# A change to a kernel

A Trainium2 kernel in raw Bass for eight cores. Each change is traced through the code before it is run; then its result is given, and at the end why.

## The inputs

From the reference program:

~~~python
D_MODEL = 1024
BATCH = 4
SEQ = 4096
DEPTH = 1
DEC_BATCH = 128
DEC_SEQ = 8
PAST_LEN = 2048
HEAD_DIM = 64
HEADS_PER_GROUP = 4
ATTN_GROUPS = ((128, 1), (512, 4), (2048, 16))
N_GROUPS = len(ATTN_GROUPS)
GROUP_WIDTH = HEADS_PER_GROUP * HEAD_DIM
WIN_STEPS = 128
BLOCK = WIN_STEPS
D_CONV = D_MODEL // 2
CONV_W = 3
D_FF = 4 * D_MODEL
ROPE_THETA = 10000.0
ALPHA = (2.0 * DEPTH) ** 0.25
BETA = (8.0 * DEPTH) ** -0.25
LN_EPS = 1e-5
ATTN_SCALE = HEAD_DIM ** -0.5
N_IN = 3 * D_CONV + 3 * N_GROUPS * GROUP_WIDTH + 2 * D_MODEL
def setup_inputs(seed: int = 0) -> dict:
    key = jax.random.key(seed)
    ks = jax.random.split(key, 20)
    f32 = jnp.float32
    def nrm(k, shape, scale):
        return jax.random.normal(k, shape, f32) * scale
    def kv_cache(k, window):
        return nrm(k, (DEPTH, DEC_BATCH, min(window, PAST_LEN), 2, HEADS_PER_GROUP, HEAD_DIM), 1.0)
    col_scale = jnp.concatenate(
        [jnp.ones((2 * D_CONV,), f32), jnp.full((D_CONV,), BETA, f32)]
        + [jnp.concatenate([jnp.ones((2 * GROUP_WIDTH,), f32), jnp.full((GROUP_WIDTH,), BETA, f32)]) for _ in range(N_GROUPS)]
        + [jnp.ones((2 * D_MODEL,), f32)])
    return {
        'x_prompt': nrm(ks[0], (BATCH, SEQ, D_MODEL), 1.0),
        'x_sample': nrm(ks[1], (DEC_BATCH, DEC_SEQ, D_MODEL), 1.0),
        'state_conv': nrm(ks[2], (DEPTH, DEC_BATCH, CONV_W - 1, D_CONV), 1.0),
        'cache_kv_w128': kv_cache(ks[3], ATTN_GROUPS[0][0]),
        'cache_kv_w512': kv_cache(ks[4], ATTN_GROUPS[1][0]),
        'cache_kv_w2048': kv_cache(ks[5], ATTN_GROUPS[2][0]),
        'w_in': nrm(ks[6], (DEPTH, D_MODEL, N_IN), D_MODEL ** -0.5) * col_scale,
        'b_gate': nrm(ks[7], (DEPTH, 2 * D_MODEL), 0.02),
        'conv_w': nrm(ks[8], (DEPTH, CONV_W, D_CONV), CONV_W ** -0.5),
        'w_conv_out': nrm(ks[9], (DEPTH, D_CONV, D_MODEL), BETA * D_CONV ** -0.5),
        'w_attn_out': nrm(ks[10], (DEPTH, GROUP_WIDTH, D_MODEL), BETA * GROUP_WIDTH ** -0.5),
        'w_o': nrm(ks[11], (DEPTH, D_MODEL, D_MODEL), BETA * D_MODEL ** -0.5),
        'ln1_g': 1.0 + nrm(ks[12], (DEPTH, D_MODEL), 0.02),
        'ln1_b': nrm(ks[13], (DEPTH, D_MODEL), 0.02),
        'w_up': nrm(ks[14], (DEPTH, D_MODEL, D_FF), BETA * D_MODEL ** -0.5),
        'w_down': nrm(ks[15], (DEPTH, D_FF, D_MODEL), BETA * D_FF ** -0.5),
        'ln2_g': 1.0 + nrm(ks[16], (DEPTH, D_MODEL), 0.02),
        'ln2_b': nrm(ks[17], (DEPTH, D_MODEL), 0.02),
    }
~~~

## The kernel

This version passes the check below. Parts that the changes do not touch are left out, as marked.

~~~python
import itertools
import numpy as np
from contextlib import ExitStack
import concourse.bass as bass
import concourse.mybir as mybir
from concourse.bass_utils import run_bass_kernel_spmd
F32 = mybir.dt.float32
BF16 = mybir.dt.bfloat16
ALU = mybir.AluOpType
AF = mybir.ActivationFunctionType
AX = mybir.AxisListType
NCORES = 8
D = 1024
KC = 8
TP = 2048
TS = 128
T = TP + TS
PF = 2048
NSEQ = 16
# ... lines 20 to 25 left out
BLOCKS = [(0, 512), (512, 512), (1024, 512), (1536, 512), (2048, 128)]
NB = len(BLOCKS)
def _sl(lo, n, step):
    return slice(lo, lo + (n - 1) * step + 1, step)
class Arena:
# ... lines 31 to 35 left out
    def alloc(self, dtype, *dims, high=False):
        n = 1
        for x in dims:
            n *= x
        nbytes = (n * (4 if dtype == F32 else 2) + 63) // 64 * 64
        cands = [i for i, (o, l) in enumerate(self.free_list) if l >= nbytes]
        assert cands, "SBUF: need %d, free=%s" % (nbytes, self.free_list)
        i = cands[-1] if high else cands[0]
        o, l = self.free_list[i]
        off = o + l - nbytes if high else o
        self.free_list[i] = (o, l - nbytes) if high else (o + nbytes, l - nbytes)
        self.free_list = [(a, b) for a, b in self.free_list if b > 0]
        ap = self.t[:, off // 4: off // 4 + nbytes // 4]
        if dtype != F32:
            ap = ap.bitcast(dtype)
        ap = ap[:, 0:n]
        if len(dims) == 2:
            ap = ap.rearrange("p (a b) -> p a b", a=dims[0])
        elif len(dims) == 3:
            ap = ap.rearrange("p (a b c) -> p a b c", a=dims[0], b=dims[1])
        elif len(dims) == 4:
            ap = ap.rearrange("p (a b c d) -> p a b c d", a=dims[0], b=dims[1], c=dims[2])
        self.spans[id(ap)] = (off, nbytes)
        self.kept.append(ap)
        return ap
    def free(self, *aps):
        for ap in aps:
            self.free_list.append(self.spans.pop(id(ap)))
        self.free_list.sort()
        out = []
        for o, l in self.free_list:
            if out and out[-1][0] + out[-1][1] == o:
                out[-1] = (out[-1][0], out[-1][1] + l)
            else:
                out.append((o, l))
        self.free_list = out
class Banks:
# ... lines 73 to 88 left out
    def end(self, key):
        return self.at[key][1]
    def free(self, key):
        return self.at[key][2]
def build_program():
# ... lines 94 to 102 left out
    wqk = din("wqk", [3, 128, 4 * KC * 128])
# ... lines 104 to 114 left out
    stc = din("stc", [128, 4 * 32])
    caches = [din("c128", [NSEQ, 128, 512]), din("c512", [NSEQ, 512, 512]), din("c2048", [NSEQ, 2048, 512])]
    tabs_d = din("tabs", [10, 128, 2 * 512])
    identf_d = din("identf", [128, 128])
    mk_d = din("mk", [128, 2 * 256])
    smk_d = din("smk", [128, 1536 + 4 * 512])
    kc_d = din("kc", [NSEQ, 128, 2 * 1664])
    vc_d = din("vc", [NSEQ, 128, 13 * 256])
    maskd_d = din("maskd", [128, 256])
# ... lines 124 to 130 left out
    kvs_o = [dout("kv128s", [NSEQ, 120, 512]), dout("kv512s", [NSEQ, 504, 512]), dout("kv2048s", [NSEQ, 2040, 512])]
    rows_d = [nc.dram_tensor("rows%d" % g, [TP, 264], F32, kind="Internal").ap() for g in range(2)]
    es = ExitStack()
    with es:
        ar = Arena(nc, es, 206 * 1024)
        psall = es.enter_context(nc.psum_tensor("ps", [128, 8 * 512], F32))
        ps = [psall[:, 512 * i:512 * (i + 1)] for i in range(8)]
# ... lines 138 to 145 stand in the diff
                     "d_wco d_wao d_wg0 d_wg1 sg mx gs "
                     "d_wo d_xf0 d_xf1 d_xf2 d_lnt wod bn sq rc ap gm bt xb x1e "
# ... lines 148 to 154 stand in the diff
        epsb = ar.alloc(F32, 1)
        mk = ar.alloc(BF16, 2, 256)
        xT = ar.alloc(BF16, KC, T)
        xpl2 = ar.alloc(BF16, KC, 2)
        qTs = [ar.alloc(BF16, 2, TS) for _ in range(3)]
        kTs = [ar.alloc(BF16, 2, TS) for _ in range(3)]
        Vs = [ar.alloc(BF16, 258) for _ in range(3)]
        qT = [ar.alloc(BF16, 2, TP)]
        kT = [ar.alloc(BF16, 2, TP)]
        Vm = [ar.alloc(BF16, 16, 4, 65)]
        kTp2, Vp2 = ar.alloc(BF16, 2, 2048), ar.alloc(BF16, 16, 4, 65)
        Pr = [ar.alloc(BF16, 2, 4, 256) for _ in range(2)]
        PTr = [ar.alloc(BF16, 8, 128) for _ in range(2)]
# ... lines 168 to 175 stand in the diff
        ok = [ar.alloc(F32, 2, 512) for _ in range(2)]
        rows = ar.alloc(F32, 6, 264)
# ... lines 178 to 195 stand in the diff
        ct = gt
# ... lines 197 to 201 left out
        ar.free(kTp2, Vp2, qT[0], kT[0], Vm[0], mx8, *Pr, *PTr)
        Ug = [ar.alloc(F32, 16, 264), ar.alloc(F32, 16, 264), U2]
        wts = ar.alloc(F32, 3, 16, 4)
# ... lines 205 to 214 stand in the diff
        gaS = ar.alloc(F32, 8, TS)
        Pall = ar.alloc(BF16, 2048)
        PT = ar.alloc(BF16, 16, 128)
        mxs = ar.alloc(F32, 2)
        tmpd = ar.alloc(F32, 4, 64)
        usum = ar.alloc(F32, 64)
# ... lines 221 to 229 stand in the diff
        wup_t, wdn_t = [ar.alloc(BF16, KC, 512)], [ar.alloc(BF16, 4, D)]
        Wo = ar.alloc(BF16, KC, D)
        xf = [ar.alloc(F32, D) for _ in range(3)]
        ar.free(Wc, Wa, tmpS, gaS, *wg_t, *gt)
        ar.free(xT, xpl2, yaT, ycT, mk, *qTs, *kTs, *Vs)
# ... lines 235 to 238 left out
        ar.free(Wo, *xf, *x1b)
        wup_t.append(ar.alloc(BF16, KC, 512))
# ... lines 241 to 253 left out
        for bi in range(4):
            fill += prev_items(2, bi)
        fill += prev_items(1, 0)
        for bi in range(NB):
            fill += proj_items(1, bi)
        for bi in range(NB):
            fill += proj_items(2, bi)
        fill += [("v", 2, p) for p in range(8)]
        conv = []
# ... lines 263 to 276 left out
        SEQ = list(head)
        def gap(src, us_):
            while src and us_ > 0:
                x = src.pop(0)
                SEQ.append(x)
                us_ -= cost(x)
            return us_
        def unit_steps(U, src, per):
            debt = 0.0
            steps = [("S", U, 0)], [("E", U, 0), ("S", U, 1)], [("E", U, 1)], []
            if U > 0:
                steps[1].append(("T", U - 1, 0))
                steps[2].append(("O", U - 1, 0))
                steps[2].append(("T", U - 1, 1))
                steps[3].append(("O", U - 1, 1))
            for st in steps:
                SEQ.extend(st)
                debt = gap(src, per / 4 + debt)
        total = sum(cost(x) for x in fill)
# ... lines 296 to 310 stand in the diff
                at.setdefault(min(j + 4, len(SEQ) - 1), []).append(("kc", x[1], x[2]))
        SEQ = [y for j, x in enumerate(SEQ) for y in [x] + at.get(j, [])]
        j = max(j for j, x in enumerate(SEQ) if x[0] == "vp") + 1
        SEQ.insert(j, ("mb",))
        ROPE, VE, KCN, TABN, VOUT, KSLOT = {}, {}, {}, {}, {}, {}
# ... lines 316 to 320 left out
        for x in SEQ:
# ... lines 322 to 356 left out
            elif x[0] == "cB":
                B.add(x, pbank(), "bs", NB * x[1] + x[2] + 1)
            elif x[0] == "ya":
# ... lines 360 to 362 left out
        N_ROPE, N_VE, N_KC = len(ROPE), ve_n, len(KCN)
        GS = []
        for f in range(8):
# ... lines 366 to 372 stand in the diff
                    GS.append(("ss", 4 * bt + (0, 1, 3, 5).index(j)))
                if bt < 4 and j == 6:
                    GS.append(("tp", bt))
                if j == 1 and 0 < bt <= 4:
                    GS.append(("sy", bt - 1))
        GS += [("gx", f) for f in range(8)]
        gbanks = itertools.cycle((4, 6, 7))
        MXN, SGN = {}, {}
        mx_n = sg_n = 0
        for x in GS:
# ... lines 383 to 413 left out
        B.turn = 0
        FM = []
# ... lines 416 to 428 left out
        for bi, (t0, n) in enumerate(BLOCKS):
# ... lines 430 to 433 left out
        WOD, UPN, DNN = {}, {}, {}
# ... lines 435 to 448 left out
        for x, k in UPN.items():
# ... lines 450 to 452 left out
        for g in range(3):
            W = WIN[g]
            step = min(W - 8, 512)
            for n in range(NSEQ):
# ... lines 457 to 468 stand in the diff
            for x in SEQ:
                if x[0] in ("qk", "pk"):
                    pe_keys(x)
                elif x[0] in ("v", "vp"):
# ... lines 473 to 477 left out
                elif x[0] == "O":
# ... lines 479 to 494 left out
        def pe_prev_ready(g, bi):
            if g == 2:
                pe.wait_ge(S["d_xp%d" % (bi % 2)], 16 * (bi // 2 + 1))
            else:
                pe.wait_ge(S["d_xq"], 16)
# ... lines 500 to 506 stand in the diff
                for hf in range(2):
                    proj(x + (hf,), w[:, 2 * x[3] + hf], xT, slice(t0, t0 + n), n)
            else:
# ... lines 510 to 512 left out
                for hf in range(2):
                    proj(x + (hf,), w[:, 2 + hf], src, slice(c0, c0 + n), n)
        def pe_values(x):
# ... lines 516 to 518 left out
            pe.wait_ge(S["d_wv%d" % W_SLOT[g]], 16 * W_USE[g])
            bank_free(x)
            tiles = []
            if kind == "v" and p == 8:
                pe.wait_ge(S["d_xm4"], 16)
# ... lines 524 to 625 left out
        def pe_sample_scores(n):
# ... lines 627 to 637 left out
            rw = slice(32 * nl, 32 * nl + 32)
# ... lines 639 to 658 left out
        def pe_sample_pv(bt):
            pe.wait_ge(S["spa"], bt + 1)
            pe.wait_ge(S["spd"], bt + 1)
            if bt == 0:
                pe.wait_ge(S["ve"], N_VE)
            for nl in range(4):
# ... lines 665 to 671 left out
                for u in range(16):
                    m = pe.matmul(ps[5][32 * nl:32 * nl + 32, 0:257], PT[:, u, 32 * nl:32 * nl + 32], Vc[nl][:, u, 0:257] if u < 13 else Vs[u - 13][:, 0:257],
                                  start=(u == 0), stop=(u == 15), tile_position=(0, 32 * nl))
# ... lines 675 to 685 stand in the diff
                elif x[0] == "tp":
                    pe_sample_tp(x[1])
                elif x[0] == "pv":
# ... lines 689 to 694 stand in the diff
                        pe.wait_ge(S["yae"], 16)
# ... lines 696 to 699 left out
                else:
                    _, f, bi = x
                    t0, n = BLOCKS[bi]
                    fs = slice(f * 128, (f + 1) * 128)
# ... lines 704 to 771 left out
        def act_program():
            for x in SEQ:
# ... lines 774 to 781 left out
                elif x[0] == "T" and x[2] == 0:
                    U = x[1]
                    act.wait_ge(S["mm"], B.end(x))
                    if U > 0:
                        act.wait_ge(S["mm"], B.end(("O", U - 1, 0)))
                    act.copy(PTr[0], ps[4].bitcast(BF16).rearrange("p (a b) -> p a b", a=8)).then_inc(S["pta"], 1)
                elif x[0] == "O" and x[2] == 1:
                    U = x[1]
                    act.wait_ge(S["mm"], B.end(x))
                    act.copy(row_tile(U, 1)[:, 0:260], ps[5][:, 0:260]).then_inc(S["uoa"], 1)
                elif x[0] in ("c0", "cH", "cC", "cB"):
                    act_conv(x)
                elif x[0] == "yw":
                    act.wait_ge(S["yw"], 5)
# ... lines 796 to 801 stand in the diff
            act_gates()
            act_out()
        def row_tile(U, t):
            if U >= 16:
                return U2[:, 2 * (U % 8) + t, :]
            return rows[:, 2 * (U % 3) + t, :]
        def row_pair(U):
            if U >= 16:
                return U2[:, 2 * (U % 8):2 * (U % 8) + 2, :]
            return rows[:, 2 * (U % 3):2 * (U % 3) + 2, :]
        def act_keys(x):
            r = ROPE[x]
            n = BLOCKS[x[2]][1] if x[0] == "qk" else min(512, 128 * DIL[x[1]])
            if r >= 2:
                act.wait_ge(S["rope"], 4 * (r - 2) + 4)
            for hf in range(2):
                act.wait_ge(S["mm"], B.end(x + (hf,)))
                act.copy(rz[r % 2][:, hf, 0:n], ps[B.bank(x + (hf,))][:, 0:n]).then_inc(S["rz"], 1)
        def act_values(x):
# ... lines 821 to 823 left out
            if kind == "v" and p == 8:
                if g == 0:
                    act.wait_ge(S["cinit"], 7)
                act.copy(Vs[g][:, 0:256], bank[:, 0:256]).then_inc(S["ve"], 1)
                nt = 1
            elif kind == "v":
                if g == 2 and p == 0:
                    act.wait_ge(S["mm"], B.end(("O", 7, 1)))
# ... lines 832 to 835 left out
                act.copy(Vm[g % 2][:, 2 * p:2 * p + 2, :, 0:64], bank.rearrange("p (v h e) -> p v h e", v=2, h=4)).then_inc(S["ve"], 1)
                nt = 2
            else:
                nt = min(2, DIL[g])
                act.copy(Vp[g][:, nt * p:nt * p + nt, :, 0:64], bank[:, 0:256 * nt].rearrange("p (v h e) -> p v h e", v=nt, h=4)).then_inc(S["ve"], 1)
            if x in VOUT:
                k = VOUT[x]
                if k >= 2:
                    act.wait_ge(S["d_vst%d" % (k % 2)], 16 * (k // 2))
                act.copy(vst[k % 2][:, 0:256 * nt], bank[:, 0:256 * nt]).then_inc(S["ve"], 1)
            if x == ("vp", 0, 0):
                act.wait_ge(S["d_xq"], 16)
                act.copy(xpl2, xqT[:, :, 510:512]).then_inc(S["xpl2"], 1)
        def act_key_copy(x):
            _, g, bi = x
            t0, n = BLOCKS[bi]
            act.wait_ge(S["rpo"], 2 * ROPE["qk", g, bi, 1] + 2)
# ... lines 853 to 855 left out
            act.copy(dst, ok[KSLOT[g, bi][0]][:, :, 0:n]).then_inc(S["kc"], 1)
# ... lines 857 to 865 left out
        def act_conv(x):
# ... lines 867 to 881 stand in the diff
            k = NB * i + bi
            hk = 6 * i + bi + 1
            if x[0] == "cH":
                act.wait_ge(S["uu"], hk - 1)
                act.wait_ge(S["mm"], B.end(x))
                act.copy(hsb[hk % 2][:, 0:n], ps[B.bank(x)][:, 0:n]).then_inc(S["hs"], 1)
            elif x[0] == "cB":
                act.wait_ge(S["uu"], hk + 1)
                if k >= 2:
                    act.wait_ge(S["yc"], k - 1)
                c0 = ct[2 * (k % 2)]
                if t0 >= TP:
                    act.wait_ge(S["us"], i + 1)
                    act.activation(c0[:, 0:n].rearrange("p (n t) -> p n t", t=8), us[:, :, 0:8], AF.Copy, scale=cw[:, 3 * i:3 * i + 1]).then_inc(S["c0"], 1)
                else:
# ... lines 897 to 902 stand in the diff
                    act.copy(csts[:, i, :, :], us[:, :, 8:10]).then_inc(S["cst"], 1)
        def act_sample_exp(bt):
# ... lines 905 to 907 left out
            act.activation(Pall, psall[:, 0:2048], AF.Exp, bias=mxs[:, 1:2], scale=SCALE).then_inc(S["sx"], 1)
        def act_sample_pt(bt):
# ... lines 910 to 912 left out
            act.copy(PT[:, 0:8, :], ps[0].bitcast(BF16).rearrange("p (a b) -> p a b", a=8)).then_inc(S["spa"], 1)
        def act_sample_y(bt):
            act.wait_ge(S["mm"], B.end(("sy", bt)))
            for h in range(4):
                ph = (h % 2) * 64
                c0 = TP + 32 * bt
# ... lines 919 to 929 stand in the diff
                if x[0] == "g":
                    _, f, bi = x
                    n = BLOCKS[bi][1]
                    for s in range(2):
# ... lines 934 to 937 left out
                            act.wait_ge(S["mx"], MXN[prev] + 1 + s)
# ... lines 939 to 944 stand in the diff
                elif x[0] == "sy":
# ... lines 946 to 956 left out
        def act_out():
            for x in FM:
                if x[0] in ("wo", "ln"):
# ... lines 960 to 964 left out
                    if 0 <= k - 3 < NT:
# ... lines 966 to 969 left out
                        act.copy(x1b[tt % 2], X1[tt]).then_inc(S["xb"], 1)
                elif x[0] == "t1":
                    tt = x[1]
                    act.wait_ge(S["mm"], B.end(x))
                    act.copy(x1B[min(tt // 4, 4)][:, :, tt % 4 * 128:tt % 4 * 128 + 128], ps[B.bank(x)][:].bitcast(BF16).rearrange("p (a b) -> p a b", a=KC)).then_inc(S["x1e"], 1)
# ... lines 975 to 1019 left out
                    dve.tensor_copy(row_tile(U, 0)[:, 0:260], ps[5][:, 0:260]).then_inc(S["uod"], 1)
# ... lines 1021 to 1028 left out
        def dve_rope(x):
# ... lines 1030 to 1036 left out
            dve.wait_ge(S["rz"], 2 * r + 1)
            if r > 0:
                dve.wait_ge(S["rpo"], 2 * (r - 1) + 1)
            dve.tensor_tensor(rt[0][:, 0:n], zA, cs, ALU.mult).then_inc(S["rope"], 1)
            dve.wait_ge(S["rz"], 2 * r + 2)
            dve.tensor_tensor(rt[1][:, 0:n], zB, sn, ALU.mult).then_inc(S["rope"], 1)
            if r > 0:
                dve.wait_ge(S["rpo"], 2 * (r - 1) + 2)
            dve.tensor_tensor(rt[2][:, 0:n], zB, cs, ALU.mult).then_inc(S["rope"], 1)
            dve.tensor_tensor(rt[3][:, 0:n], zA, sn, ALU.mult).then_inc(S["rope"], 1)
        def dve_max(x):
# ... lines 1048 to 1054 left out
            if U < 16 and U >= 3 and hp == 0:
                dve.wait_ge(S["d_row%d" % (U % 3)], 16 * (U // 3))
# ... lines 1057 to 1059 left out
        def dve_front_done():
            dve.wait_ge(S["rpo"], 2 * N_ROPE)
            dve.wait_ge(S["rope"], 4 * N_ROPE)
            dve.wait_ge(S["ve"], N_VE)
            dve.wait_ge(S["kc"], N_KC)
            dve.wait_ge(S["uod"], 15)
            dve.wait_ge(S["uoa"], 15)
# ... lines 1067 to 1072 stand in the diff
                    dve.wait_ge(S["cst"], 2 * i)
                dve.wait_ge(S["mm"], B.end(("cC0", i)))
# ... lines 1075 to 1079 left out
            k = NB * i + bi
            hk = 6 * i + bi + 1
            v3 = lambda a: a.rearrange("p (n t) -> p n t", t=8)
            if x[0] == "cC":
                dve.wait_ge(S["mm"], B.end(x))
                dve.wait_ge(S["hs"], hk + 1)
                if t0 >= TP:
                    dve.tensor_tensor(us[:, :, 2:10], v3(ps[B.bank(x)][:, 0:n]), v3(hsb[hk % 2][:, 0:n]), ALU.mult).then_inc(S["uu"], 1)
# ... lines 1088 to 1092 left out
            if t0 >= TP:
                c0, c1 = v3(c0), v3(c1)
                s1, s2 = us[:, :, 1:9], us[:, :, 2:10]
                dve.wait_ge(S["us"], i + 1)
# ... lines 1097 to 1105 left out
            dve.tensor_tensor(ycT[:, i, t0:t0 + n], bsb[k % 2][:, 0:n], y, ALU.mult).then_inc(S["yc"], 1)
# ... lines 1107 to 1115 left out
            dve.tensor_tensor(wts2[:, 0], nbv[0], nbv[1], ALU.min).then_inc(S["yw"], 1)
            dve.wait_ge(S["yw"], 1)
            dve.tensor_tensor(wts2[:, 1], wts2[:, 0], nbv[2], ALU.min).then_inc(S["yw"], 1)
            dve.wait_ge(S["yw"], 2)
            for g in range(3):
                dve.tensor_tensor(wts[:, g], wts2[:, 1], nbv[g], ALU.subtract).then_inc(S["yw"], 1)
            dve.wait_ge(S["yw"], 6)
            for g in range(3):
                dve.tensor_tensor(wtd[:, g], wts[:, g], dv[g], ALU.mult).then_inc(S["yw"], 1)
            dve.wait_ge(S["yw"], 9)
            dve.tensor_tensor(wts2[:, 0], wtd[:, 0], wtd[:, 1], ALU.add).then_inc(S["yw"], 1)
            dve.wait_ge(S["yw"], 10)
            dve.tensor_tensor(wts2[:, 1], wts2[:, 0], wtd[:, 2], ALU.add).then_inc(S["yw"], 1)
# ... lines 1129 to 1132 left out
                dve.tensor_tensor(wtd[:, g], wts[:, g], wts2[:, 0], ALU.mult).then_inc(S["yw"], 1)
# ... lines 1134 to 1136 left out
        def dve_merge(c):
# ... lines 1138 to 1145 left out
            dve.tensor_tensor(yat[:, 4 * c:4 * c + 4, :].rearrange("p s (h e) -> p s h e", h=4), u2, u1, ALU.add).then_inc(S["yat"], 1)
        def dve_sample_max(bt):
# ... lines 1148 to 1150 left out
            dve.tensor_reduce(mxs[:, 0:1], psall[:, 0:2048], AX.X, ALU.max).then_inc(S["smx"], 1)
            dve.wait_ge(S["smx"], 2 * bt + 1)
            dve.tensor_scalar(mxs[:, 1:2], mxs[:, 0:1], -SCALE, None, ALU.mult).then_inc(S["smx"], 1)
        def dve_sample_pt(bt):
# ... lines 1155 to 1157 left out
            dve.tensor_copy(PT[:, 8:16, :], ps[1].bitcast(BF16).rearrange("p (a b) -> p a b", a=8)).then_inc(S["spd"], 1)
        def dve_sample_o(bt):
            dve.wait_ge(S["mm"], B.end(("pv", 4 * bt + 3)))
            dve.tensor_tensor(tmpd, ps[5][:, 0:256].rearrange("p (h e) -> p h e", h=4), maskd, ALU.mult).then_inc(S["ep"], 1)
            dve.wait_ge(S["ep"], 4 * bt + 1)
            dve.tensor_reduce(usum, tmpd.rearrange("p h e -> p e h"), AX.X, ALU.add).then_inc(S["ep"], 1)
            dve.reciprocal(recs, ps[5][:, 256:257]).then_inc(S["ep"], 1)
# ... lines 1165 to 1167 left out
            dve.tensor_scalar(yas, usum, recs[:, 0:1], None, ALU.mult).then_inc(S["ep"], 1)
        def dve_gates():
            dve.wait_ge(S["yat"], 4)
            dve.wait_ge(S["mm"], B.end(("ya", 3)))
            dve.wait_ge(S["yc"], 4 * NB)
            dve.wait_ge(S["d_cst"], 32)
# ... lines 1174 to 1180 stand in the diff
                    _, f, bi = x
                    n = BLOCKS[bi][1]
# ... lines 1183 to 1230 left out
        def dve_out():
# ... lines 1232 to 1278 left out
            dve_scale(NT + NT - 1)
# ... lines 1280 to 1287 stand in the diff
            for bi in range(1, NB):
                pool_xm(bi)
            pool_w(2)
            pool_xp(0)
            pool_xp(1)
            for x in SEQ:
                if x[0] in ("qk", "pk"):
                    pool_rope(x)
                if x[0] == "vp" and x[1] == 2 and x[2] % 2 == 1:
# ... lines 1297 to 1300 left out
                    elif bi == 2:
# ... lines 1302 to 1314 stand in the diff
                    pool.wait_ge(S["mm"], B.end(x))
                    pool_wcv(x[1] + 2)
                if x == ("O", 20, 1):
                    pool.wait_ge(S["d_vst0"], 16 * ((len(VOUT) + 1) // 2))
                    pool.wait_ge(S["d_vst1"], 16 * (len(VOUT) // 2))
                    pool.wait_ge(S["mm"], B.end(("O", 15, 1)))
                    for s in range(3):
                        pool.wait_ge(S["d_row%d" % s], 16 * len(range(s, 16, 3)))
                    pool.dma_start(out=Wc, in_=wco.rearrange("p (k c) -> p k c", k=4)).then_inc(S["d_wco"], 16)
# ... lines 1324 to 1332 stand in the diff
                        pool.wait_ge(S["yw"], 15)
                    for g in range(2):
                        u, w = weighted(g, c)
# ... lines 1336 to 1347 stand in the diff
                    pool_kt(x[1] + 2)
# ... lines 1349 to 1352 left out
                if x[0] == "g" and x[2] == NB - 1 and x[1] < 6:
                    pool.wait_ge(S["mm"], B.end(("g4", x[1], NB - 1)))
# ... lines 1355 to 1363 left out
                pool.tensor_tensor(X1[tt], X1[tt], lnt[:, 1, :], ALU.add).then_inc(S["bt"], 1)
            pool.wait_ge(S["x1e"], NT)
            for G in range(1, 8):
                if G >= 2:
                    pool.wait_ge(S["mm"], B.end([x for x in UPN if x[1] == G - 2][-1]))
# ... lines 1369 to 1375 left out
                pool.tensor_tensor(yst[tt % 4], yst[tt % 4], lnt[:, 1, :], ALU.add).then_inc(S["bt"], 1)
        def pool_up(G):
            pool.dma_start(out=wup_t[G % 2], in_=wup[G].rearrange("p (k c) -> p k c", k=KC)).then_inc(S["d_wup%d" % (G % 2)], 16)
# ... lines 1379 to 1386 stand in the diff
            pool.dma_start(out=xT[:, :, t0:t0 + n], in_=xmt[:, KC * t0:KC * (t0 + n)].rearrange("p (k n) -> p k n", k=KC)).then_inc(S["d_xm%d" % bi], 16)
        def pool_xp(bi):
            pool.dma_start(out=xpT[bi % 2], in_=xpt[:, KC * 512 * bi:KC * 512 * (bi + 1)].rearrange("p (k n) -> p k n", k=KC)).then_inc(S["d_xp%d" % (bi % 2)], 16)
        def pool_wcv(i):
            pool.dma_start(out=wcv_t[i % 2], in_=wcv[i].rearrange("p (s k c) -> p s k c", s=3, k=KC)).then_inc(S["d_wcv%d" % (i % 2)], 16)
        def pool_wg(f):
            pool.dma_start(out=wg_t[f % 2], in_=wg[f].rearrange("p (s k c) -> p s k c", s=2, k=KC)).then_inc(S["d_wg%d" % (f % 2)], 16)
        def pool_kt(n):
            pool.dma_start(out=KTc[n % 2], in_=kc_d[n].rearrange("p (a k) -> p a k", a=2)).then_inc(S["d_kt%d" % (n % 2)], 16)
        def pool_vc(n):
            pool.dma_start(out=Vc[n % 4][:, :, 0:256], in_=vc_d[n].rearrange("p (u c) -> p u c", u=13)).then_inc(S["d_vc%d" % (n % 4)], 16)
        def pool_rope(x):
# ... lines 1399 to 1403 left out
            else:
# ... lines 1405 to 1407 left out
                elif (g, bi) in KCN:
                    s, c = KSLOT[g, bi]
                    k = KCN[g, bi]
                    if k > 2:
                        pool.wait_ge(S["kc"], k - 2)
                        pool.wait_ge(S["d_ok%d" % s], 16 * (c - 1))
# ... lines 1414 to 1420 left out
            pool.wait_ge(S["rope"], 4 * r + 2)
            pool.tensor_tensor(dst[:, 0, :], rt[0][:, 0:n], rt[1][:, 0:n], ALU.subtract).then_inc(S["rpo"], 1)
            pool.wait_ge(S["rope"], 4 * r + 4)
            pool.tensor_tensor(dst[:, 1, :], rt[2][:, 0:n], rt[3][:, 0:n], ALU.add).then_inc(S["rpo"], 1)
        def sp_program():
            left = list(COPIES)
            def copy_at(mm):
                if left:
# ... lines 1429 to 1437 stand in the diff
            for x in SEQ:
                if x[0] in ("qk", "pk") and ROPE[x] == TABEND[x[0:3]] and n_tab < len(TAB):
                    sp.wait_ge(S["rope"], 4 * ROPE[x] + 4)
                    sp_tab(n_tab)
                    n_tab += 1
                if x[0] == "kc":
                    _, g, bi = x
                    t0, n = BLOCKS[bi]
                    s, c = KSLOT[g, bi]
                    lo = max(t0, TP - WIN[g])
                    dst = kn_o[g] if bi == 4 else kp_o[g][:, :, lo - (TP - WIN[g]):t0 + n - (TP - WIN[g])]
                    sp.wait_ge(S["rpo"], 2 * ROPE["qk", g, bi, 1] + 2)
                    sp.dma_start(out=dst.rearrange("h p n -> p h n"), in_=ok[s][:, :, lo - t0 if bi < 4 else 0:n]).then_inc(S["d_ok%d" % s], 16)
                if x in VOUT:
                    _, g, p = x
                    v = vst[VOUT[x] % 2]
                    sem = S["d_vst%d" % (VOUT[x] % 2)]
                    sp.wait_ge(S["ve"], VE[x][1])
# ... lines 1456 to 1462 left out
                if x[0] == "O" and x[2] == 1:
                    U = x[1]
                    if U < 16:
                        g, u = U // 8, U % 8
                        sp.wait_ge(S["uod"], U + 1)
                        sp.wait_ge(S["uoa"], U + 1)
                        if g == 0:
                            dst = rows_d[0][256 * u:256 * u + 256, :].rearrange("(t i) c -> i t c", t=2)
# ... lines 1471 to 1513 stand in the diff
            for k in range(3):
                sp_xf(k)
            for k in range(3, NT):
                sp.wait_ge(S["wod"], 2 * (k - 3) + 2)
                sp_xf(k)
                if k % 2 == 0:
                    copy_at(B.end(("wo", k - 3, 0)))
            sp.wait_ge(S["gm"], NT)
# ... lines 1522 to 1531 stand in the diff
                sp.wait_ge(S["bt"], NT + tt + 1)
                sp.dma_start(out=y_o[tt * 128:(tt + 1) * 128, :], in_=yst[tt % 4]).then_inc(S["d_yst%d" % (tt % 4)], 16)
            sp.wait_ge(S["d_cpy"], 16 * len(COPIES))
            for s in range(2):
                sp.wait_ge(S["d_ok%d" % s], 16 * max(c for q, c in KSLOT.values() if q == s))
                sp.wait_ge(S["d_vst%d" % s], 16 * len(range(s, len(VOUT), 2)))
            sp.wait_ge(S["d_cst"], 32)
            for s in range(4):
                sp.wait_ge(S["d_yst%d" % s], 16 * len(range(s, NT, 4)))
        def sp_tab(k):
            kind, g, bi = TAB[k]
            src = bi if kind == "qk" else 5 + bi if g == 2 else 9
            sp.dma_start(out=tab[k % 3], in_=tabs_d[src].rearrange("p (a n) -> p a n", a=2)).then_inc(S["d_tab%d" % (k % 3)], 16)
# ... lines 1545 to 1558 left out
def _host_constants():
# ... lines 1560 to 1567 left out
    smk = np.zeros((128, 1536 + 4 * 512), np.float32)
# ... lines 1569 to 1573 left out
    for bt in range(4):
# ... lines 1575 to 1581 left out
    maskd = np.zeros((128, 4, 64), np.float32)
# ... lines 1583 to 1589 left out
def _prep_inputs(inp):
    f = np.float32
    w_in = np.asarray(inp["w_in"][0], f)
    wqk = np.empty((3, 128, 4, KC * 128), f)
# ... lines 1594 to 1612 left out
    ident, m_cur, m_prev, smk, maskd = _host_constants()
# ... lines 1614 to 1689 left out
~~~

## The check

Each version is built for the chip and then run in the instruction-level simulator with its race detector on. The run must end, and the outputs must be finite and agree with the reference within bounds. A version can fail by a data race, a semaphore race, a deadlock, NaN or inf, wrong values, a read of memory that it has not written, or a refusal by the build. The simulator fills memory that was never written with NaN and refuses most reads of bytes that still belong to an earlier tile.

## Change 1, to the kernel above

~~~diff
--- before.py
+++ after.py
@@ -138,8 +138,8 @@
         pe, act, dve, pool, sp = nc.tensor, nc.scalar, nc.vector, nc.gpsimd, nc.sync
         S = {}
         for name in ("mm cinit xpl2 rz rope rpo ve kc mb ex nb pta ptd uod uoa yw yp ys yat yae2 "
-                     "d_const d_const2 d_xp0 d_xp1 d_xq d_xm0 d_xm1 d_xm2 d_xm3 d_xm4 d_tab0 d_tab1 d_tab2 "
-                     "d_wqk0 d_wqk1 d_wv0 d_wv1 d_ok0 d_ok1 d_vst0 d_vst1 d_row0 d_row1 d_row2 d_u0 d_u1 d_cpy "
+                     "d_const d_const2 d_const3 d_xp0 d_xp1 d_xq d_xm0 d_xm1 d_xm2 d_xm3 d_xm4 d_tab0 d_tab1 d_tab2 "
+                     "d_wq0 d_wq1 d_wk0 d_wk1 d_wv0 d_wv1 d_ok0 d_ok1 d_vst0 d_vst1 d_row0 d_row1 d_row2 d_u0 d_u1 d_cpy "
                      "vo1 qb0 qbd sx smx spa spd ep yae "
                      "d_smk d_kt0 d_kt1 d_vc0 d_vc1 d_vc2 d_vc3 d_wcv0 d_wcv1 d_stc d_cst "
                      "hs us uu c0 cv bs yc cst "
@@ -148,7 +148,6 @@
                      "d_wup0 d_wup1 d_wdn0 d_wdn1 rl sqd sqa acc d_yst0 d_yst1 d_yst2 d_yst3").split():
             S[name] = es.enter_context(nc.semaphore("s_" + name))
         B = Banks()
-        identf = ar.alloc(F32, 128)
         identb = ar.alloc(BF16, 128)
         bg = ar.alloc(F32, 16)
         cw = ar.alloc(F32, 12)
@@ -168,8 +167,10 @@
         mx8 = ar.alloc(F32, 8)
         kTp = [ar.alloc(BF16, 2, 128), ar.alloc(BF16, 2, 512), kTp2]
         Vp = [ar.alloc(BF16, 1, 4, 65), ar.alloc(BF16, 4, 4, 65), Vp2]
-        wqk_t = [ar.alloc(BF16, 4, KC, 128) for _ in range(2)]
-        wv_t = [ar.alloc(BF16, KC, 256) for _ in range(2)]
+        wqk_t, wv_t = [], []
+        for _ in range(2):
+            wqk_t.append(ar.alloc(BF16, 4, KC, 128))
+            wv_t.append(ar.alloc(BF16, KC, 256))
         tab = [ar.alloc(F32, 2, 512) for _ in range(3)]
         rz = [ar.alloc(F32, 2, 512) for _ in range(2)]
         rt = [ar.alloc(F32, 512) for _ in range(4)]
@@ -178,18 +179,22 @@
         vst = [ar.alloc(F32, 512) for _ in range(2)]
         xpT = [ar.alloc(BF16, KC, 512) for _ in range(2)]
         xqT = ar.alloc(BF16, KC, 512)
+        smk = ar.alloc(BF16, 1536 + 4 * 512, high=True)
+        KTc = [ar.alloc(BF16, 2, 1664, high=True)]
         ar.free(xqT, *xpT)
         qT.append(ar.alloc(BF16, 2, TP))
         kT.append(ar.alloc(BF16, 2, TP))
         Vm.append(ar.alloc(BF16, 16, 4, 65))
-        ar.free(qT[1], kT[1], Vm[1], kTp[0], kTp[1], Vp[0], Vp[1], rows, *wqk_t, *wv_t, *tab, *rz, *rt, *ok, *vst)
+        ar.free(kTp[0], kTp[1], Vp[0], Vp[1])
+        stt = ar.alloc(F32, 4, NSEQ, 2)
+        ar.free(wqk_t[0], wv_t[0])
+        wcv_t = [ar.alloc(BF16, 3, KC, 128) for _ in range(2)]
+        ar.free(qT[1], kT[1], Vm[1], rows, wqk_t[1], wv_t[1], *tab, *rz, *rt, *ok, *vst)
         U2 = ar.alloc(F32, 16, 264)
-        wcv_t = [ar.alloc(BF16, 3, KC, 128) for _ in range(2)]
         uext = ar.alloc(F32, 2 + TP)
         us = ar.alloc(F32, NSEQ, 10)
         hsb = [ar.alloc(F32, 512) for _ in range(2)]
         bsb = [ar.alloc(F32, 512) for _ in range(2)]
-        stt = ar.alloc(F32, 4, NSEQ, 2)
         cstp = ar.alloc(F32, 4, 2)
         csts = ar.alloc(F32, 4, NSEQ, 2)
         gt = [ar.alloc(F32, 512) for _ in range(4)]
@@ -205,10 +210,9 @@
         wtd = ar.alloc(F32, 3, 16, 4)
         wts2 = ar.alloc(F32, 2, 16, 4)
         yat = ar.alloc(BF16, 16, 256)
-        KTc = [ar.alloc(BF16, 2, 1664)]
+        KTc.append(ar.alloc(BF16, 2, 1664))
         ar.free(Ug[0], Ug[1], wts, wtd, wts2, yat)
         Vc = [ar.alloc(BF16, 13, 258) for _ in range(4)]
-        KTc.append(ar.alloc(BF16, 2, 1664))
         ar.free(U2, uext, us, stt, cstp, csts, *wcv_t, *hsb, *bsb)
         mixB = [ar.alloc(BF16, 8, n) for t0, n in BLOCKS]
         tmpS = ar.alloc(F32, 8, TS)
@@ -221,9 +225,9 @@
         recs = ar.alloc(F32, 1)
         yas = ar.alloc(F32, 64)
         Qbd = ar.alloc(BF16, 3, 2, NSEQ, 32)
-        smk = ar.alloc(BF16, 1536 + 4 * 512)
         maskd = ar.alloc(F32, 4, 64)
-        ar.free(Qbd, tmpd, usum, recs, yas, mxs, PT, Pall, smk, maskd, *KTc, *Vc)
+        identf = ar.alloc(F32, 128)
+        ar.free(Qbd, tmpd, usum, recs, yas, mxs, PT, Pall, smk, maskd, identf, *KTc, *Vc)
         hid = [[mixB[bi][:, 4 * par:4 * par + 4, :] for bi in range(NB)] for par in range(2)]
         lnt = ar.alloc(F32, 2, D)
         lns = [ar.alloc(F32, 16) for _ in range(4)]
@@ -296,15 +300,19 @@
         for U in range(16):
             unit_steps(U, fill, total / 16 if U < 15 else 1e9)
         for U in range(16, 24):
-            unit_steps(U, conv, 7.0)
+            unit_steps(U, conv, 5.0)
         SEQ += [("T", 23, 0)]
         gap(conv, 1.7)
         SEQ += [("O", 23, 0), ("T", 23, 1)]
         gap(conv, 1.7)
         SEQ += [("O", 23, 1)]
+        SEQ.append(("yl",))
+        gap(conv, 22.0)
         SEQ.append(("yw",))
-        SEQ += conv
-        SEQ += [("ya", c) for c in range(4)]
+        gap(conv, 10.0)
+        for c in range(4):
+            SEQ.append(("ya", c))
+            gap(conv, 6.0 if c < 3 else 1e9)
         at = {}
         for j, x in enumerate(SEQ):
             if x[0] == "qk" and x[3] == 1 and (x[2] == 4 or 512 * x[2] + 512 > TP - WIN[x[1]]):
@@ -366,7 +374,10 @@
             for bi in range(NB):
                 k = NB * f + bi
                 GS.append(("g", f, bi))
-                bt, j = k // 7, k % 7
+                bt, j = (k - 2) // 7, (k - 2) % 7
+                if k < 2:
+                    GS.append(("qb", k))
+                    continue
                 if j == 0 and 0 < bt <= 4:
                     GS.append(("pv", bt - 1))
                 if bt < 4 and j in (0, 1, 3, 5):
@@ -457,12 +468,14 @@
                 for r0 in range(0, W - 8, step):
                     nr = min(step, W - 8 - r0)
                     COPIES.append((kvs_o[g][n, r0:r0 + nr, :], caches[g][n, 8 + r0:8 + r0 + nr, :]))
+        FMIX = [(x, j) for j, x in enumerate(x for x in FM if x[0] in ("u", "d") and x not in FM[:FM.index(("d", 0, 0))])]
         def bank_free(key):
             f = B.free(key)
             if f is not None:
                 pe.wait_ge(S[f[0]], f[1])
         W_SLOT = (0, 0, 1)
         W_USE = (1, 2, 1)
+        assert all(x[1] == 2 for x in SEQ[SEQ.index(("O", 11, 1)):] if x[0] in ("qk", "pk", "v", "vp"))
         def tile_at(g, idx):
             return idx // DIL[g], idx % DIL[g]
         def pe_program():
@@ -500,7 +513,7 @@
         def pe_keys(x):
             g, bi = x[1], x[2]
             w = wqk_t[W_SLOT[g]]
-            pe.wait_ge(S["d_wqk%d" % W_SLOT[g]], 16 * W_USE[g])
+            pe.wait_ge(S["d_w%s%d" % ("q" if x[0] == "qk" and x[3] == 0 else "k", W_SLOT[g])], 16 * W_USE[g])
             if x[0] == "qk":
                 pe.wait_ge(S["d_xm%d" % bi], 16)
                 t0, n = BLOCKS[bi]
@@ -675,11 +688,12 @@
                 m.then_inc(S["mm"], 1)
         def pe_sample_sy(bt):
             pe.wait_ge(S["ep"], 4 * bt + 4)
+            if bt == 0:
+                pe.wait_ge(S["d_const3"], 32)
             bank_free(("sy", bt))
             pe.transpose(ps[5][0:64, 384:512], yas, identf).then_inc(S["mm"], 1)
         def pe_gates():
             pe.wait_ge(S["yc"], 4 * NB)
-            pe.wait_ge(S["d_const"], 48)
             for x in GS:
                 if x[0] == "ss":
                     pe_sample_scores(x[1])
@@ -689,6 +703,8 @@
                     pe_sample_pv(x[1])
                 elif x[0] == "sy":
                     pe_sample_sy(x[1])
+                elif x[0] == "qb":
+                    continue
                 elif x[0] == "gx":
                     f = x[1]
                     if f == 0:
@@ -796,6 +812,9 @@
                     act.activation(wts, wts, AF.Exp).then_inc(S["yw"], 1)
                 elif x[0] == "ya":
                     c = x[1]
+                    if c == 0:
+                        for s in range(2):
+                            act.wait_ge(S["d_vst%d" % s], 16 * len(range(s, len(VOUT), 2)))
                     act.wait_ge(S["mm"], B.end(x))
                     act.copy(yaT[:, :, 0:TP].rearrange("p c (q s) -> p c s q", s=16)[:, :, 4 * c:4 * c + 4, :],
                              ps[B.bank(x)].bitcast(BF16).rearrange("p (c s q) -> p c s q", c=2, s=4)).then_inc(S["yae2"], 1)
@@ -867,15 +886,12 @@
             i = x[1]
             if x[0] == "c0":
                 h0 = 6 * i
-                if i == 0:
-                    act.wait_ge(S["d_stc"], 16)
-                else:
+                if i > 0:
                     act.wait_ge(S["uu"], h0 - 1)
                     act.wait_ge(S["cv"], 2 * NB * i)
                     act.wait_ge(S["cst"], 2 * i)
                 act.wait_ge(S["mm"], B.end(("cH0", i)))
                 act.copy(hsb[h0 % 2][:, 0:2], ps[B.bank(("cH0", i))][:, 0:2]).then_inc(S["hs"], 1)
-                act.copy(us[:, :, 0:2], stt[:, i, :, :]).then_inc(S["us"], 1)
                 return
             bi = x[2]
             t0, n = BLOCKS[bi]
@@ -897,6 +913,10 @@
                     act.activation(c0[:, 0:n], uext[:, t0:t0 + n], AF.Copy, scale=cw[:, 3 * i:3 * i + 1]).then_inc(S["c0"], 1)
                 act.wait_ge(S["mm"], B.end(x))
                 act.copy(bsb[k % 2][:, 0:n], ps[B.bank(x)][:, 0:n]).then_inc(S["bs"], 1)
+                if bi == 3:
+                    if i == 0:
+                        act.wait_ge(S["d_stc"], 16)
+                    act.copy(us[:, :, 0:2], stt[:, i, :, :]).then_inc(S["us"], 1)
                 if bi == 4:
                     act.wait_ge(S["uu"], 6 * i + 6)
                     act.copy(cstp[:, i, :], uext[:, TP:TP + 2]).then_inc(S["cst"], 1)
@@ -919,11 +939,6 @@
                 act.copy(yaT[ph:ph + 64, h // 2, c0:c0 + 32].rearrange("p (a b) -> p a b", a=4),
                          ps[5][0:64, 384:512].rearrange("p (a h b) -> p a h b", a=4, h=4)[:, :, h, :]).then_inc(S["yae"], 1)
         def act_gates():
-            act.wait_ge(S["qb0"], 1)
-            for g in range(3):
-                for h in range(4):
-                    rw = slice(32 * h, 32 * h + 32)
-                    act.copy(Qbd[rw, g, :, :, 8 * h:8 * h + 8], qTs[g][rw, :, :].rearrange("p a (n t) -> p a n t", t=8)).then_inc(S["qbd"], 1)
             act.wait_ge(S["yc"], 4 * NB)
             last = None
             for x in GS:
@@ -939,6 +954,11 @@
                         act.wait_ge(S["mm"], B.end(key))
                         act.activation(dst, ps[B.bank(key)][:, 0:n], AF.Sigmoid, bias=bg[:, 8 * s + f:8 * s + f + 1]).then_inc(S["sg"], 1)
                     last = x
+                elif x[0] == "qb":
+                    act.wait_ge(S["qb0"], 1)
+                    for g, h in itertools.product(range(3), (2 * x[1], 2 * x[1] + 1)):
+                        rw = slice(32 * h, 32 * h + 32)
+                        act.copy(Qbd[rw, g, :, :, 8 * h:8 * h + 8], qTs[g][rw, :, :].rearrange("p a (n t) -> p a n t", t=8)).then_inc(S["qbd"], 1)
                 elif x[0] == "tp":
                     act_sample_exp(x[1])
                     act_sample_pt(x[1])
@@ -1067,6 +1087,12 @@
         def dve_conv(x):
             i = x[1]
             if x[0] == "c0":
+                if i == 0:
+                    for s in range(2):
+                        dve.wait_ge(S["d_ok%d" % s], 16 * max(c for q, c in KSLOT.values() if q == s))
+                if i == 2:
+                    for s in range(3):
+                        dve.wait_ge(S["d_row%d" % s], 16 * len(range(s, 16, 3)))
                 if i > 0:
                     dve.wait_ge(S["c0"], NB * i)
                     dve.wait_ge(S["cv"], 2 * NB * i)
@@ -1174,7 +1200,7 @@
             dve.memset(Qbd, 0.0).then_inc(S["qb0"], 1)
             for i in range(4):
                 dve.memset(Vc[i][:, :, 256:258], 1.0).then_inc(S["vo1"], 1)
-            dve.wait_ge(S["d_const"], 64)
+            dve.wait_ge(S["d_const3"], 32)
             last = None
             for x in GS:
                 if x[0] == "g":
@@ -1280,8 +1306,10 @@
             for tt in (NT - 2, NT - 1):
                 dve_gamma(NT + tt, yst[tt % 4])
         def pool_program():
-            pool_w(0)
+            pool_wqk(0, 0)
             pool_xm(0)
+            pool_wv(0)
+            pool_wqk(0, 1)
             pool.dma_start(out=xqT, in_=xqt.rearrange("p (k n) -> p k n", k=KC)).then_inc(S["d_xq"], 16)
             pool.dma_start(out=identb, in_=identf_d).then_inc(S["d_const2"], 16)
             pool.dma_start(out=mk, in_=mk_d.rearrange("p (a k) -> p a k", a=2)).then_inc(S["d_const2"], 16)
@@ -1302,13 +1330,12 @@
                         pool.wait_ge(S["mm"], B.end(("v", 0, 8)))
                         pool.wait_ge(S["mm"], B.end(("vp", 0, 0)))
                         pool_w(1)
-                if x == ("v", 2, 7):
+                if x == ("O", 10, 1):
                     pool.wait_ge(S["mm"], B.end(x))
-                    pool.wait_ge(S["rope"], 4 * N_ROPE)
-                    pool.wait_ge(S["rpo"], 2 * N_ROPE)
-                    pool.wait_ge(S["ve"], N_VE)
-                    pool.wait_ge(S["kc"], N_KC)
-                    pool.wait_ge(S["mm"], B.end(("O", 14, 1)))
+                    pool.dma_start(out=smk, in_=smk_d).then_inc(S["d_smk"], 16)
+                    pool_kt(0)
+                if x == ("O", 11, 1):
+                    pool.wait_ge(S["mm"], B.end(x))
                     for i in range(2):
                         pool_wcv(i)
                 if x[0] == "cB" and x[2] == 4 and x[1] < 2:
@@ -1324,9 +1351,9 @@
                     pool.dma_start(out=Wa, in_=wao.rearrange("p (k c) -> p k c", k=2)).then_inc(S["d_wao"], 16)
                     pool_wg(0)
                     pool_wg(1)
-                if x[0] == "yw":
+                if x[0] == "yl":
                     pool.wait_ge(S["mm"], B.end(("O", 23, 1)))
-                    pool_kt(0)
+                    pool_kt(1)
                 if x[0] == "ya":
                     c = x[1]
                     if c == 0:
@@ -1336,12 +1363,8 @@
                         pool.tensor_tensor(u, u, w, ALU.mult).then_inc(S["yp"], 1)
             pool.wait_ge(S["mm"], B.end(("ya", 3)))
             pool.wait_ge(S["yat"], 4)
-            pool_kt(1)
             for n in range(4):
                 pool_vc(n)
-            pool.wait_ge(S["yc"], 4 * NB)
-            pool.wait_ge(S["d_cst"], 32)
-            pool.dma_start(out=smk, in_=smk_d).then_inc(S["d_smk"], 16)
             for x in GS:
                 if x[0] == "ss" and x[1] + 2 < NSEQ:
                     pool.wait_ge(S["mm"], B.end(x))
@@ -1379,8 +1402,14 @@
         def pool_dn(G):
             pool.dma_start(out=wdn_t[G % 2], in_=wdn[G].rearrange("p (k c) -> p k c", k=4)).then_inc(S["d_wdn%d" % (G % 2)], 16)
         def pool_w(g):
+            pool_wqk(g, 0)
+            pool_wqk(g, 1)
+            pool_wv(g)
+        def pool_wqk(g, j):
             s = W_SLOT[g]
-            pool.dma_start(out=wqk_t[s], in_=wqk[g].rearrange("p (j k c) -> p j k c", j=4, k=KC)).then_inc(S["d_wqk%d" % s], 16)
+            pool.dma_start(out=wqk_t[s][:, 2 * j:2 * j + 2], in_=wqk[g][:, 2 * KC * 128 * j:2 * KC * 128 * (j + 1)].rearrange("p (j k c) -> p j k c", j=2, k=KC)).then_inc(S["d_w%s%d" % ("qk"[j], s)], 16)
+        def pool_wv(g):
+            s = W_SLOT[g]
             pool.dma_start(out=wv_t[s], in_=wv[g].rearrange("p (k c) -> p k c", k=KC)).then_inc(S["d_wv%d" % s], 16)
         def pool_xm(bi):
             t0, n = BLOCKS[bi]
@@ -1429,9 +1458,10 @@
                     o, i = left.pop(0)
                     sp.wait_ge(S["mm"], mm)
                     sp.dma_start(out=o, in_=i).then_inc(S["d_cpy"], 16)
-            for k in range(3):
+            sp_tab(0)
+            sp.wait_ge(S["d_xm0"], 16)
+            for k in range(1, 3):
                 sp_tab(k)
-            sp.dma_start(out=identf, in_=identf_d).then_inc(S["d_const"], 16)
             sp.dma_start(out=bg, in_=bgt).then_inc(S["d_const"], 16)
             sp.dma_start(out=cw, in_=cwt).then_inc(S["d_const"], 16)
             n_tab = 3
@@ -1471,43 +1501,33 @@
                         else:
                             dst = rows_d[1][512 * (u // 2):512 * (u // 2) + 512, :].rearrange("(i r) c -> i r c", r=4)[:, 2 * (u % 2):2 * (u % 2) + 2, :]
                         sp.dma_start(out=dst, in_=row_pair(U)).then_inc(S["d_row%d" % (U % 3)], 16)
-                    if 4 <= U < 16:
+                    if 2 <= U < 6:
+                        for _ in range(4):
+                            copy_at(B.end(x))
+                    elif 6 <= U < 21:
                         copy_at(B.end(x))
-                        copy_at(B.end(x))
-                    if U == 17:
-                        sp.wait_ge(S["mm"], B.end(("v", 2, 7)))
-                        sp.wait_ge(S["kc"], N_KC)
-                        sp.wait_ge(S["rpo"], 2 * N_ROPE)
-                        for s in range(3):
-                            sp.wait_ge(S["d_row%d" % s], 16 * len(range(s, 16, 3)))
-                        for s in range(2):
-                            sp.wait_ge(S["d_ok%d" % s], 16 * max(c for q, c in KSLOT.values() if q == s))
-                if x == ("S", 16, 0):
-                    sp.wait_ge(S["uoa"], 15)
-                    sp.wait_ge(S["uod"], 15)
-                    sp.wait_ge(S["mm"], B.end(("v", 2, 7)))
-                    sp.wait_ge(S["kc"], N_KC)
-                    sp.wait_ge(S["ve"], N_VE)
-                    sp.wait_ge(S["rpo"], 2 * N_ROPE)
-                    sp.wait_ge(S["rope"], 4 * N_ROPE)
-                    for s in range(2):
-                        sp.wait_ge(S["d_ok%d" % s], 16 * max(c for q, c in KSLOT.values() if q == s))
-                    sp.dma_start(out=stt, in_=stc.rearrange("p (i n j) -> p i n j", i=4, j=2)).then_inc(S["d_stc"], 16)
-                if x[0] == "yw":
+                    if U == 11:
+                        sp.dma_start(out=stt, in_=stc.rearrange("p (i n j) -> p i n j", i=4, j=2)).then_inc(S["d_stc"], 16)
+                if x[0] == "yl":
                     sp.wait_ge(S["mm"], B.end(("O", 23, 1)))
                     sp.wait_ge(S["nb"], 96)
                     for g in range(2):
+                        sp.wait_ge(S["d_row%d" % g], 16 * len(range(g, 16, 3)))
+                    sp.wait_ge(S["d_row2"], 16 * len(range(2, 16, 3)))
+                    for g in range(2):
                         sp.dma_start(out=Ug[g], in_=rows_d[g].rearrange("(p s) c -> p s c", s=16)).then_inc(S["d_u%d" % g], 16)
-                if x[0] == "cB" and x[2] < 4:
+                if x[0] == "cB" and x[2] < 4 and SEQ.index(x) > SEQ.index(("yw",)):
                     copy_at(B.end(x))
             sp.wait_ge(S["cst"], 8)
             sp.dma_start(out=convp_o, in_=cstp.rearrange("p i j -> p (i j)")).then_inc(S["d_cst"], 16)
             sp.dma_start(out=convs_o, in_=csts.rearrange("p i n j -> p (i n j)")).then_inc(S["d_cst"], 16)
-            sp.wait_ge(S["yat"], 4)
             sp.wait_ge(S["yc"], 4 * NB)
-            sp.wait_ge(S["mm"], B.end(("ya", 3)))
             sp.wait_ge(S["d_cst"], 32)
-            sp.dma_start(out=maskd, in_=maskd_d.rearrange("p (a b) -> p a b", a=4)).then_inc(S["d_const"], 16)
+            sp.dma_start(out=maskd, in_=maskd_d.rearrange("p (a b) -> p a b", a=4)).then_inc(S["d_const3"], 16)
+            sp.dma_start(out=identf, in_=identf_d).then_inc(S["d_const3"], 16)
+            for x in GS:
+                if x[0] == "g" and x[1:] in ((6, 3), (7, 1), (7, 4)):
+                    copy_at(B.end(("g4",) + x[1:]))
             sp.wait_ge(S["yae"], 16)
             for j in range(2):
                 sp.dma_start(out=lnt[:, j, :], in_=lnp[j].partition_broadcast(128)).then_inc(S["d_lnt"], 16)
@@ -1522,10 +1542,9 @@
             sp.wait_ge(S["bt"], NT)
             for j in range(2):
                 sp.dma_start(out=lnt[:, j, :], in_=lnp[2 + j].partition_broadcast(128)).then_inc(S["d_lnt"], 16)
-            for x in FM:
-                if x[0] == "u" and x[1] > 0:
-                    if UPN[x] % 2 == 1:
-                        copy_at(B.end(x) - 1)
+            for x, j in FMIX:
+                if j % 6 == 0:
+                    copy_at(B.end(x if x[0] == "u" else x + (1,)))
             while left:
                 copy_at(B.end(("u", 7, 0, 0)))
             for tt in range(NT):
~~~

### Trace

1. The diff, in order:
 - Semaphores: `d_const3` is new; `d_wqk*` splits into `d_wq*` and `d_wk*`.
 - Arena: `identf` moves late; `smk` and `KTc[0]` go high and early; `stt` and `wcv_t` come before `U2`.
 - Schedule: `SEQ` gains `yl` and interleaves conv with `ya`; `GS` gains `qb`; `FMIX` is new.
 - PE: `pe_keys` waits change; `d_const` 48 goes; `pe_sample_sy` waits `d_const3`.
 - ACT: a `d_vst` wait at `ya`; the `us` copy moves to `cB` 3; the Qbd copies move to `qb`.
 - DVE: `d_ok` and `d_row` waits at `c0`; `d_const3` 32.
 - Pool: split weight loads; earlier `smk`, `wcv`, `kt`.
 - SP: constants, `stt`, `Ug`, copies and maskd/identf move.

2. Does the front still fit? From identb to mk: 256+64+64+64+1024 = 1472. xT 34816 gives 36288, xpl2 64, the sample tiles 4800: 41152. qT, kT, Vm 24704: 65856. kTp2, Vp2 16512: 82368. Pr 8192, PTr 4096, mx8 64: 94720. kTp 2560, Vp 2688: 99968. Weights 24576: 124544. tab 12288, rz, rt, ok 8192 each: 161408. rows 6336, vst 4096: 171840. xpT and xqT 24576: 196416. The arena has 210944, so 14528 remain. smk 7168 and KTc[0] 6656 take 13824, leaving 704. qT[1], kT[1], Vm[1] need 24704 where 24576 were freed, 128 more. It fits with 576 left, and the high bytes have no earlier owner.

3. Are `stt` and `wcv_t` loaded over live bytes? The freed kTp[0], kTp[1], Vp[0], Vp[1] run 5248 bytes; `stt` (512) is exactly kTp[0]. The two `wcv_t` (12288) cover kTp[1], Vp[0], Vp[1] and 7552 bytes of wqk_t[0]. Pool loads them after `B.end(("O", 11, 1))`. The assertion says only group 2 projections follow, and `W_SLOT` puts group 2 in slot 1. By the row destination, `512 * (u // 2)`, group 1's units 8 and 9 hold the first block, so prior keys end before 11. `stt` follows `uod`/`uoa` 12. Both are closed.

4. Where do the conv buffers land? U2 (16896) takes 640 bytes of wqk_t[0], wv_t[0], wqk_t[1] and 3968 of wv_t[1]. Fill runs out at U=15 and U2 is first written for U=16, when those weights are spent. uext, us, hsb, bsb, cstp, csts and gt fill tab, rz and 5312 of rt. The hidden lines 197 to 201 hold the yaT and ycT allocations. With ycT first, its 17408 bytes cover rt's last 2880, ok's 8192 and rows' 6336, exactly. Chunk i=2 begins at 8704, rows at 11072, so the `d_row` wait at i == 2 comes in time, and `d_ok` at i == 0 guards ok. yaT then covers vst, guarded by ACT's `d_vst` wait. The placed waits agree with that order.

5. Does ACT's first `hsb` write, without `d_stc`, overtake rope reads of tab or rz? The removed SP block had waited `rope` 4*N_ROPE. ACT's conv follows units whose scores need group 2's keys, and DVE handles the last ropes in `SEQ` order before unit 15's maxima. The Trainium skill's PSUM page gives VectorE a strict FIFO queue. The exact exp wait lies in left-out lines; the printed order shows no inversion.

6. Is `us` filled before use? `cB` 3 writes `us[:, :, 0:2]` with `us` i+1; `cB` 4 and DVE wait `us` i+1. For i > 0, ACT's `c0` waited `cv` 10·i, so the previous reads are done. The first copy waits `d_stc` 16. Closed.

7. Are the split weights matched? Half q is `[:, 0:2]` on `d_wq`, half k is `[:, 2:4]` on `d_wk`. `qk` with x[3]=0 uses `2*0+hf`; x[3]=1 and `pk` use 2+hf. Each use adds 16, so slot 0 reaches 32 for group 1. The counts agree.

8. Late arena. KTc[1] sits after yat over Pr/PTr, loaded after O 23. mixB[0] and [1] take 16384 of the 17152 bytes left after Vc; mixB[2] begins in the 2880-byte gap over PTr, which `free` merges with the bytes from stt on, and mixB[3] and mixB[4] (2048) follow it. In the large region maskd lies at 41984, on hsb; identf follows it, on hsb too. SP has waited O 23, `yc` 20 and `d_cst` 32 before loading either. The dropped `yat` and `ya` waits guard neither place. PE and DVE both wait `d_const3` 32, the full sum of its two loads.

9. Does the Qbd split count right? Each `qb` makes 3·2 copies, so `qbd` ends at 12 as before. `qb` 0 and 1 follow g 0 and 1; the first `ss` comes at k=2. The last k is 39: bt=5, j=2, beyond every bt condition; the last `sy` is at k=31. PE skips `qb` explicitly. The hidden DVE and bank loops must ignore unknown items.

10. `d_const` now totals 32, from bg and cw. PE's 48 is gone, and through it a printed link from bg to the sigmoids. Does some left-out line wait 48? That would hang. The old code used cw in ACT's `cB` long before `pe_gates`, with no printed `d_const` wait either, and `dve_front_done` names none. cw's old guard therefore lies in an unseen line, or in the order of later loads on SP's queue. The DMA page says a semaphore increment is strongly ordered behind that engine's earlier writes, and later `d_tab` loads follow bg and cw and are consumed by rope. With tab spread over all 16 engines, that supports an order for both operands. It stays the weakest link, and the page also warns that completion is not FIFO per issuing engine.

11. `FMIX` and `yl` alter only DRAM copy pacing and marks. SP's Ug loads wait every `d_row` total (96, 80, 80). `pool_kt(1)` waits O 23. Copy targets touch no on-chip tile.

12. The arena moves and counts close. The riskiest accesses are the reads of bg and cw after the `d_const` 48 wait disappears; the line that carries them is the chain of later `sp_tab` loads and rope waits. A left-out wait at 48 would hang, or a strict detector could report bg as a race. No printed line fixes either, so a narrow pass is forecast.

Verdict before the run: it passes the check (chance of passing: 54 in 100).

### Result

The version deadlocked.

~~~text
DeadlockException: Deadlock detected!
simulate(): machine quiescent with 5 timeline(s) still parked — deadlock:
  Core 0: PE waits for ACT, ACT waits for SP, SP waits for PE.
  Core 0: PE is stuck at I-8793 (EventSemaphore, just before kernel.py:786): s_rl (Sem203) is 140 and must be >= 141. ACT I-11071 (Activation, kernel.py:1004) would add 1, but comes 7 instructions after I-11064, where ACT is stuck; 19 more instructions would add to it.
  Core 0: ACT is stuck at I-11064 (EventSemaphore, just before kernel.py:969): s_d_yst0 (Sem207) is 0 and must be >= 16. SP I-14912 (DMACopy, kernel.py:1552) would add 16, but comes 21 instructions after I-14891, where SP is stuck; 4 more instructions would add to it.
  Core 0: SP is stuck at I-14891 (EventSemaphore, just before kernel.py:1460): s_mm (Sem100) is 973 and must be >= 975. PE I-8797 (Matmult, kernel.py:786) would add 1, but comes 4 instructions after I-8793, where PE is stuck; 55 more instructions would add to it.
  Core 0: DVE is stuck at I-13848 (EventSemaphore, just before kernel.py:1283): s_rl (Sem203) is 140 and must be >= 141. ACT I-11071 (Activation, kernel.py:1004) would add 1, but comes 7 instructions after I-11064, where ACT is stuck; 19 more instructions would add to it.
  Core 0: PL is stuck at I-14504 (EventSemaphore, just before kernel.py:1399): s_gm (Sem195) is 21 and must be >= 22. DVE I-13873 (TensorTensor, kernel.py:1256) would add 1, but comes 25 instructions after I-13848, where DVE is stuck; 12 more instructions would add to it.
~~~

## Trying a fix

No step of the trace found this. SP stands in `copy_at` for `s_mm` 975 while PE has given 973. PE, like DVE, waits for `s_rl` 141 from ACT. ACT waits for `s_d_yst0` 16, the store of output tile 0, which SP issues only after the copies. Pool's `s_gm` 21 is NT = 17 plus four, so the four `yst` slots are filled and the fifth tile needs a store. The change set this off: `FMIX` paces copies by `u` and `d` items to the end of `FM`, one per six, so `left` outlasts the tail; the old rule used copies faster. No copy that SP issues ahead of the `yst` stores may wait for a matmul that depends on one of them. Cutting `FMIX` before `("u", 7, 0, 0)` supplies that; the printed drain already waits only there.

~~~diff
--- before.py
+++ after.py
@@ -469,5 +469,5 @@
                     nr = min(step, W - 8 - r0)
                     COPIES.append((kvs_o[g][n, r0:r0 + nr, :], caches[g][n, 8 + r0:8 + r0 + nr, :]))
-        FMIX = [(x, j) for j, x in enumerate(x for x in FM if x[0] in ("u", "d") and x not in FM[:FM.index(("d", 0, 0))])]
+        FMIX = [(x, j) for j, x in enumerate(x for x in FM[:FM.index(("u", 7, 0, 0))] if x[0] in ("u", "d") and x not in FM[:FM.index(("d", 0, 0))])]
         def bank_free(key):
             f = B.free(key)
~~~

Every token tile needs group 7's up projection before its output exists, so PE reaches `("u", 7, 0, 0)` without any output store; all remaining copies then issue and the stores follow. The total on `d_cpy` stays 96 copies, and no on-chip space changes. The key is likely an item of `FM`, since `B.end` takes it and `UPN` has the same form. The main risk is a second fault hidden until now, such as a race on bg or cw. Chance of passing: 77 in 100.

The patched version passed the check.

The pass confirms that the paced waits closed the cycle and that `("u", 7, 0, 0)` is an item of `FM`, which the forecast called likely from printed uses. The patch cures the fault. It gives up the change's spacing past that item: copies still in `left` are issued together by the drain before the first `yst` store. The run shows no race on bg or cw; the patched version was not run on a chip.

## Why change 1 failed

A semaphore wait holds everything that its engine issues later. So a wait on SP ahead of the `yst` stores may count only matmuls that no such store has to precede. This comes from the code and the message. The old loop had no upper group bound either, but it took a copy at every second "u" item, and the copies most likely ran out before the tail; the drain after it waits for nothing later than `("u", 7, 0, 0)`. A chip would hang as well, since the Trainium skill's page on debugging hangs lists unsatisfiable semaphore waits as a cause.

The trace in hindsight. Step 11 went wrong: "`FMIX` and `yl` alter only DRAM copy pacing and marks." It judged the copies by the memory they touch and not by the wait inside `copy_at`, `sp.wait_ge(S["mm"], mm)`, which holds SP's whole stream. It never asked how far `FMIX` reaches or what SP issues afterwards. Both could be read from the print: the filter has no upper group bound, and the loop stands ahead of the `yst` stores. Seventeen final tiles (2176 tokens, 128 to a tile) share four slots (`yst[tt % 4]`), so the output work must wait for those stores.

Step 10 spent the doubt on a missing `d_const` wait; the patched version leaves that removal in place and its run shows no fault there. The hang it feared from an unseen 48 wait was not what happened. Step 4 also has a slip of 64 bytes. The buffers it lists take 5248 bytes of `rt`, not 5312, which leaves 2944, so `rt`'s rest, `ok` and `rows` come to 17472 and `ycT`'s 17408 does not cover them exactly. No run failed by it.

To carry over. When paced copies on a DMA-issuing queue gain waits on another engine's progress, take each count waited for and check that nothing needed to reach it (here the `yst` stores) is issued after that wait on the same queue.
